# A change to a kernel

A Trainium2 kernel in raw Bass. Each change is traced through the code before it is run; then its result is given, and at the end why.

## The inputs

From the reference program:

~~~python
D_MODEL = 1024
BATCH = 1
SEQ = 512
DEPTH = 2
HEAD_DIM = 64
ROT_DIM = HEAD_DIM // 4
ROPE_THETA = 500000.0
A_GROUPS = ((128, 1), (512, 4), (2048, 16))
A_HEADS = 8
B_HEADS = D_MODEL // (2 * HEAD_DIM)
D_FF = ((8 * D_MODEL // 3 + 255) // 256) * 256
CONV_WIDTH = 3
Q_BLOCK = 128
N_A_LAYERS = DEPTH // 2
N_B_LAYERS = DEPTH - N_A_LAYERS
NORM_EPS = 1e-6
SUBLN_EPS = 1e-5
NEG_INF = -1e30
kernel_name = "yoco_dilated_diffattn_convffn_block"
~~~

The reference program's inputs, by name, type and shape:

~~~text
x: float32 [1, 512, 1024]
c: float32 [1, 1024]
positions: int32 [1, 512]
mod_mix_w: float32 [2, 1024, 3072]
mod_mix_b: float32 [2, 3072]
mod_ffn_w: float32 [2, 1024, 3072]
mod_ffn_b: float32 [2, 3072]
norm_pre_mix: float32 [2, 1024]
norm_post_mix: float32 [2, 1024]
norm_pre_ffn: float32 [2, 1024]
norm_post_ffn: float32 [2, 1024]
ffn_w_gate: float32 [2, 1024, 2816]
ffn_w_up: float32 [2, 1024, 2816]
ffn_conv_w: float32 [2, 3, 2816]
ffn_conv_b: float32 [2, 2816]
ffn_w_down: float32 [2, 2816, 1024]
a_w_qkv: float32 [1, 1024, 4608]
a_w_o: float32 [1, 512, 1024]
kv_norm: float32 [1024]
kv_mod_w: float32 [1024, 2048]
kv_mod_b: float32 [2048]
b_w_k: float32 [1024, 1024]
b_w_v: float32 [1024, 1024]
b_w_q: float32 [1, 1024, 1024]
b_lambda_q1: float32 [1, 64]
b_lambda_k1: float32 [1, 64]
b_lambda_q2: float32 [1, 64]
b_lambda_k2: float32 [1, 64]
b_subln: float32 [1, 128]
b_w_o: float32 [1, 1024, 1024]
~~~

## The kernel

This version passes the check below. Parts that the changes do not touch are left out, as marked.

~~~python
import math
from contextlib import ExitStack
import numpy as np
import concourse.bass as bass
from concourse import mybir
F32 = mybir.dt.float32
F32R = mybir.dt.float32r
BF16 = mybir.dt.bfloat16
I32 = mybir.dt.int32
ALU = mybir.AluOpType
ACT = mybir.ActivationFunctionType
AX = mybir.AxisListType
P = 128
# ... lines 14 to 22 left out
CLASSES = 4
# ... lines 24 to 27 left out
        self.stream, self.k, self.step, self.before = stream, k, step, before
# ... lines 29 to 39 left out
    def done(self, sig, ahead=0):
        return self._number(sig, ahead, 1)
    def here(self, sig, ahead=0):
        event = self.n.get(sig.stream, 0) + ahead
        return sig.sems[event % sig.k], sig.step
    def at(self, stream, k):
        assert self.turn is None or self.per.get(stream, 0) % k == 0, (stream, k)
        return self.n.get(stream, 0) % k
    def passed(self, stream, events=1):
        self.n[stream] = self.n.get(stream, 0) + events
# ... lines 50 to 71 left out
def yoco_trunk(nc, x, c, positions, mod_mix_w, mod_mix_b, mod_ffn_w, mod_ffn_b,
# ... lines 73 to 76 left out
    _, T, D = x.shape
    FF = ffn_w_gate.shape[2]
    DT = D // P
    FT = FF // P
    NT = T // P
    A_INNER = a_w_o.shape[1]
    PAIRS = A_INNER // P
# ... lines 84 to 88 left out
    WARM, WARM_START = 24, 8
    assert (T, D, NT) == (512, 1024, CLASSES) and FT == 22 and PAIRS == 4 and HEADS_B == 8
    MIX, FFN, KV = (0, 3 * DT), (6 * DT, 9 * DT), 12 * DT
    NMOD = 14 * DT
    C_ROW, PRE_MIX, POST_MIX, PRE_FFN, POST_FFN, KVN = 0, DT, 3 * DT, 5 * DT, 7 * DT, 9 * DT
    NVEC = 10 * DT
    CONV = 4 * FT
    with ExitStack() as ctx:
# ... lines 97 to 99 left out
        raw = sb("raw", [P, 3, 1024])
        whi = sb("whi", [P, 3, 1024], F32R)
        wlo = sb("wlo", [P, 3, 1024], F32R)
        mraw = sb("mraw", [P, 2, DT // 2, 2 * P])
        macc = sb("macc", [P, DT, P])
        identf = sb("identf", [P, P])
# ... lines 106 to 123 left out
        tmp = sb("tmp", [P, 4, T])
# ... lines 125 to 134 left out
        with ffn_mem:
            hhi = sb("hhi", [P, DT, T], F32R, ffn_mem)
            hlo = sb("hlo", [P, DT, T], F32R, ffn_mem)
            ghi = sb("ghi", [P, FT, T], F32R, ffn_mem)
            glo = sb("glo", [P, FT, T], F32R, ffn_mem)
        with l0_mem:
            sb("h_area0", [P, 2 * DT, T], F32, l0_mem)
            qhi, qlo, khi0, klo0 = (sb(name, [P, 3, T], F32R, l0_mem) for name in ("qhi", "qlo", "khi0", "klo0"))
            vA = sb("vA", [P, 3, NT, A_INNER], F32, l0_mem)
# ... lines 144 to 146 left out
            oA = sb("oA", [P, PAIRS, NT, P], F32, l0_mem)
            masks = sb("masks", [P, (6 * CLASSES + 2) * P], BF16, l0_mem)
        with ExitStack() as o_mem:
            ohi = sb("ohi", [P, PAIRS, T], F32R, o_mem)
            olo = sb("olo", [P, PAIRS, T], F32R, o_mem)
# ... lines 152 to 185 left out
        buffers_a = token_buffers("a", 8 * 1024)
# ... lines 187 to 193 left out
        ps = pb("ps", [P, 8, T])
# ... lines 195 to 211 left out
        def signal(name, stream, k=1, step=1, before=0):
            return Signal(nc, ctx, name, stream, k, step, before)
        w_landed = signal("w_landed", "chunk", 3, 16)
        hi_ready = signal("hi_ready", "chunk")
        lo_ready = signal("lo_ready", "chunk")
        chunk_used = signal("chunk_used", "chunk")
        acc_free = signal("acc_free", "bank", 3)
        t_ready = signal("t_ready", "tjob")
        t_free = signal("t_free", "tjob", 2)
# ... lines 221 to 223 left out
        maxed = signal("maxed", "unit")
# ... lines 225 to 230 left out
        o_rms = signal("o_rms", "unit1")
        o_normed = signal("o_normed", "unit1")
        roped = signal("roped", "rope")
# ... lines 234 to 239 stand in the diff
        qk_heads = signal("qk_heads", "gsplit")
        qk_rests = signal("qk_rests", "gsplit")
        o_turned = signal("o_turned", "ojob")
        o_split = signal("o_split", "ojob")
# ... lines 244 to 248 left out
        y_done = signal("y_done", "ydone")
# ... lines 250 to 254 left out
        u_ready = signal("u_ready", "tok")
# ... lines 256 to 267 left out
        s_chain = signal("s_chain", "schain")
# ... lines 269 to 293 left out
        m_known = signal("m_known", "m_known")
        m0_summed = signal("m0_summed", "m0_summed")
        stored = signal("stored", "stored", 1, 16)
# ... lines 297 to 302 stand in the diff
            return slice(j * P, (j + 1) * P)
        def by_class(ap):
            return ap.rearrange("p (i c) -> p c i", c=CLASSES)
        def classed(ap):
            return ap.rearrange("p (c i) -> p c i", c=CLASSES)
# ... lines 308 to 311 left out
        def _(sp):
            at = Count(sp)
            def load(src, cols=P):
                sp.wait_ge(*at.done(lo_ready, -3))
                k = src.shape[1]
                dst = raw[:, at.at("chunk", 3), 0:k * cols].rearrange("p (k n) -> p k n", n=cols)
                sp.dma_start(dst, src).then_inc(*at.here(w_landed))
                at.passed("chunk")
            def load_rows(w, kt):
                for k in range(kt):
                    sp.wait_ge(*at.done(lo_ready, -3))
                    sp.dma_start(raw[:, at.at("chunk", 3), :], w[k * P:(k + 1) * P, :]).then_inc(*at.here(w_landed))
                    at.passed("chunk")
            def columns(w, start, cols=P):
                return w[:, bass.ds(start, cols)].rearrange("(k p) n -> p k n", p=P)
            sp.dma_start(rows[C_ROW:C_ROW + DT, 0, :], c[0].rearrange("(r n) -> r n", n=P)).then_inc(*at.here(vec_landed))
            for dst, src in ((PRE_MIX, norm_pre_mix), (POST_MIX, norm_post_mix), (PRE_FFN, norm_pre_ffn), (POST_FFN, norm_post_ffn)):
                sp.dma_start(rows[dst:dst + 2 * DT, 0, :], src.rearrange("l (r n) -> (l r) n", n=P)).then_inc(*at.here(vec_landed))
            sp.dma_start(rows[KVN:KVN + DT, 0, :], kv_norm.rearrange("(r n) -> r n", n=P)).then_inc(*at.here(vec_landed))
# ... lines 331 to 340 stand in the diff
                    sp.dma_start(mstart[:, j], mod_mix_w[0][k0:k0 + D // 2, col:col + 4 * P].rearrange("(k p) n -> p k n", p=P)).then_inc(mods_landed[j].sems[0], 16)
                for n in (2 * half, 2 * half + 1):
                    load_values(0, n)
            def load_pair(pair):
                for g, w in KINDS:
                    load(columns(a_w_qkv[0][:, (g * 3 + w) * A_INNER:(g * 3 + w + 1) * A_INNER], pair * P))
            load_pair(0)
            for g in (1, 2):
                for n in range(DT // 2):
# ... lines 350 to 355 stand in the diff
                    load(columns(ffn_w_gate[layer], ft * P))
                    load(columns(ffn_w_up[layer], ft * P))
                for ft in range(FT):
# ... lines 359 to 371 left out
            for t in range(NT):
                sp.wait_ge(*at.done(x_new))
                sp.dma_start(out[0][t * P:(t + 1) * P, :], x_tok[:, t, :]).then_inc(*at.here(stored))
                at.passed("tok")
                at.passed("stored")
            sp.wait_ge(*at.done(stored, -1))
        @block.tensor
        def _(pe):
            at = Count(pe)
            def product(out_, w, rhs_hi, rhs_lo, first, last):
                slot, cols = w
# ... lines 383 to 385 left out
            def project(rhs, k0, k1, ksteps=DT, first=True, last=True, stride=P, col0=0, done=True, open_=True):
                bank = acc[at.at("bank", 3)]
                slot = at.at("chunk", 3)
                if open_:
                    if first:
                        pe.wait_ge(*at.done(acc_free, -3))
                    pe.wait_ge(*at.done(lo_ready))
                for k in range(k0, k1):
                    mm = product(bank[:], (slot, slice(k * stride + col0, k * stride + col0 + P)), rhs[0](k), rhs[1](k),
                                 first and k == 0, last and k == ksteps - 1)
                if done:
                    mm.then_inc(*at.here(chunk_used))
# ... lines 398 to 400 left out
            def keep_warm(n, bank=None):
                for _ in range(n):
                    pe.matmul((pv_acc if bank is None else bank), identb[:], causal[:], start=True, stop=True)
# ... lines 404 to 424 left out
            def spread_gain(diag):
                pe.wait_ge(*at.done(diag_ready))
                at.passed("diag")
                bank = job()
                job_done(pe.matmul(bank, onesf[:], diag, start=True, stop=True))
            def token_products(hi, lo, slot, t, k, first, last):
                for w, part in ((whi, hi), (wlo, hi), (whi, lo)):
                    for half in range(2):
                        mm = pe.matmul(ps[:, 2 * t + half, :], part[:, k, tile_cols(t)], w[:, slot, half * 512:half * 512 + 512],
                                       start=(first and w is whi and part is hi), stop=(last and part is lo))
                return mm
            def enter(sources, order):
                norms = len(set(order))
                banks, slots = [], []
# ... lines 439 to 442 left out
                def half(b, h, k0=0, k1=DT):
                    cols = slice(2 * P * h, 2 * P * h + 2 * P)
                    hi, lo = sources[b]
                    for k in range(k0, k1):
                        mm = product(banks[b][:, cols], (slots[b], slice(k * P, (k + 1) * P)), hi(k)[:, cols], lo(k)[:, cols],
                                     k == 0, k == DT - 1)
                    return mm
                for h in range(2):
                    seen = -1
                    for n, b in enumerate((0, 2, 1) if norms > 1 else (0, 1, 2)):
# ... lines 453 to 457 left out
                        last = norms > 1 and b == 2 and h == 1
                        mm = half(b, h, 0, DT - 1 if last else DT)
# ... lines 460 to 471 left out
            def turn_x(t):
                pe.wait_ge(*at.done(u_ready, t | 1))
                pe.wait_ge(*at.done(x_rms, t))
                for k in range(DT):
                    col = (k % 2) * 2 * P + (t % 2) * P
                    ins = pe.matmul(ps[:, t // 2 * 4 + k // 2, col:col + P], x_tok[:, t, tile_cols(k)], rdiag[:, t, :],
                                    start=True, stop=True)
                ins.then_inc(*at.here(x_turned, t))
            def token_stage(hi, lo, kt, diags=None, gated=False, norms=True, turn_last=None, lead=1):
# ... lines 481 to 498 left out
                for k in range(kt - 3):
                    if k >= lead:
                        operands(k)
                    for t in range(2 if k < lead else 0, NT):
                        mm = token_products(hi, lo, at.at("chunk", 3), t, k, k == 0, False)
                    mm.then_inc(*at.here(chunk_used))
                    at.passed("chunk")
                slots = [(at.n["chunk"] + b) % 3 for b in range(3)]
                for t in range(NT):
                    for b in range(3):
                        if t == 0:
                            operands(kt - 3 + b, b)
                        mm = token_products(hi, lo, slots[b], t, kt - 3 + b, kt == 3 and b == 0, b == 2)
# ... lines 512 to 515 left out
                    if t < NT - 1:
                        mm.then_inc(*at.here(y_done))
                        at.passed("ydone")
                at.passed("chunk", 3)
                if norms:
                    turn_x(1)
                    pe.wait_ge(*at.done(u_ready, 2))
# ... lines 523 to 554 left out
            def values_chunk(g, c, between=None):
                pe.wait_ge(*at.done(lo_ready))
                if g == 0:
                    pe.wait_ge(*at.done(h_ready, 2 * c + 1))
                slot = at.at("chunk", 3)
                for t in range(NT):
                    if t == 2 and between is not None:
                        between()
                    if g and c == 0:
                        pe.wait_ge(*at.done(v_out, t - NT))
# ... lines 565 to 573 stand in the diff
                mm.then_inc(*at.here(chunk_used))
                at.passed("chunk")
                if c == DT // 2 - 1:
                    at.passed("vout", NT)
            def pair_columns(first, n):
                at.passed("mod", 2 * n)
                pe.wait_ge(*at.done(m_summed, -1))
                columns_of([macc[:, 2 * ((first + j) % 4) + half, :] for j in range(n) for half in range(2)])
# ... lines 582 to 585 left out
            for k in range(DT):
                if k < 4:
                    pe.wait_ge(*at.done(t_free, -1 - k % 2))
# ... lines 589 to 602 left out
            def part(half):
                h = tiles(hhi, hlo)
                bank = ps[:, at.at("abank", 2), :]
                slot = at.at("chunk", 3)
                if half == 0:
                    pe.wait_ge(*at.done(pair_free, -2))
                    pe.wait_ge(*at.done(lo_ready))
                for k in range(half * DT // 2, (half + 1) * DT // 2):
                    mm = product(bank, (slot, slice(k * P, (k + 1) * P)), h[0](k), h[1](k), k == 0, k == DT - 1)
                if half:
                    mm.then_inc(*at.here(chunk_used))
                    at.passed("chunk")
                    at.passed("abank")
            def first_pair():
                for s in range(6):
                    if s < 2:
                        pe.wait_ge(*at.done(v_out, s - NT))
                    part(0)
                    part(1)
            def attend_pair(proj, pair):
                def group_scores(hh, g, cls, passes):
                    r = slice(hh * HEAD_DIM, (hh + 1) * HEAD_DIM)
                    for n in passes:
# ... lines 626 to 628 left out
                        mm = pe.matmul(out_, q[r, g, tile_cols(cls)], k[r, g, keys], start=(n == 0 and (g == 0 or (g, hh) == (1, 1))),
                                       stop=(n == 2), skip_group_check=True)
                    return mm
                def scores_pair(p):
                    if p:
                        pe.wait_ge(*at.done(maxed, 2 * p - 1))
                    for wide, close in ((0, 1), (1, 0)):
                        for n in range(3):
                            group_scores(wide, 0, p, (n,))
                            if wide and n == 0:
                                pe.wait_ge(*at.done(close_done, p))
                            for g in (1, 2):
                                mm = group_scores(close, g, p, (n,))
                        mm.then_inc(*at.here(ps_ready if wide else close_done, p))
                def turn_prob(p, hh):
                    pe.wait_ge(*at.done(exped, 2 * p + hh))
                    src = head_prob(p, hh, proj)
                    turn_tiles([src[:, tile_cols(e)] for e in range(4)])
                    turn_tiles([src[:, tile_cols(e)] for e in (4, 5)])
                def values(p, hh, back):
                    pe.wait_ge(*at.done(t_free, back))
                    pe.wait_ge(*at.done(t_free, back + 1))
                    pe.wait_ge(*at.done(o_out, 2 * p + hh - 1))
# ... lines 652 to 666 stand in the diff
                    scores_pair(0)
                    part(0)
                    part(1)
                    for p in range(CLASSES):
                        turn_prob(p, 0)
                        part(p % 2 if p < 3 else 1)
                        turn_prob(p, 1)
                        values(p, 0, -4)
                        if p < CLASSES - 1:
                            scores_pair(p + 1)
                            part(1 - p % 2)
                            values(p, 1, -2)
                            part(p % 2)
                    pair_columns((6, 8, 12)[pair], (2, 4, 2)[pair])
                    values(3, 1, -3)
# ... lines 682 to 707 stand in the diff
            for g in (1, 2):
                for c in range(DT // 2):
                    values_chunk(g, c)
                    if (g, c) in ((1, 2), (2, 1), (2, 3)):
                        pair_columns({(1, 2): 0, (2, 1): 2, (2, 3): 4}[g, c], 2)
# ... lines 713 to 724 stand in the diff
                for n in range(2 * FT):
                    if n > 2:
                        project(h, 0, DT)
# ... lines 728 to 739 left out
            def head_body(attend, proj, back):
                hk, hq = tiles(khi, klo), tiles(hhi, hlo)
                units = 0
                for s in range(7):
# ... lines 744 to 761 left out
                    if attend and s < 4:
                        n = s
                        L = (n + 1) * P
                        sc = scores_of(s, proj)
                        pe.wait_ge(*at.done(exped, -1 if proj or s == 0 else -2))
# ... lines 767 to 770 left out
                        for comp in range(2):
                            mm = pe.matmul(sc[:, comp, n * P:L], identb[:], causal[:, 3 * P:T], start=False, stop=True)
                        mm.then_inc(*at.here(s_ready))
# ... lines 774 to 782 left out
                    if attend and 3 <= s <= 6:
                        n = s - 3
                        pe.wait_ge(*at.done(t_free, -2 if s < 6 else -1))
                        pe.wait_ge(*at.done(o_out, n - units - 1))
                        for e in range(n + 1):
                            mm = pe.matmul(pv_acc[:, 0:P], aprobT[:, tile_cols(e)], vA1[:, e, :], start=(e == 0), stop=(e == n))
                        mm.then_inc(*at.here(pv_ready, n - units))
# ... lines 790 to 795 left out
            with at.loop(HEADS_B - 2, chunk=3, bank=3, tjob=6, unit=4, unit1=4, turnover=1):
# ... lines 797 to 800 left out
                turn_tiles([osb1[:, t, :] for t in range(NT)])
            token_stage(ohi1, olo1, HEADS_B, (tmp[:, 0, :], tmp[:, 1, :]), turn_last=turn_last_of_b, lead=2)
            ffn(4, False)
# ... lines 804 to 812 stand in the diff
                act.wait_ge(*at.done(t_ready))
                return turned[at.at("tjob", 2)]
            def job_read(ins):
                ins.then_inc(*at.here(t_free))
                at.passed("tjob")
            def spread_gain(half):
                bank = job_ready()
                job_read(act.activation(gb[:, half * T:half * T + T], bank, ACT.Copy))
            def junk(j):
                return tmp[:, 2 * j:2 * j + 2, :].rearrange("p a n -> p (a n)")
            def token_stage(kt, buffers, norms, diags=False):
# ... lines 824 to 836 left out
                def square_y(t):
                    act.wait_ge(*(at.done(chunk_used, 2 - split[0]) if t == NT - 1 else at.done(y_done, t)))
# ... lines 839 to 848 left out
                def fronts(pair, norm, ahead=0):
                    pre, shift = norm[1:]
                    act.wait_ge(*at.done(x_turned, 2 * pair + 1))
                    act.wait_ge(*at.done(n_ready, ahead - 2))
                    slot = (at.n.get("norm", 0) + ahead) % 2
# ... lines 854 to 856 left out
                    ins.then_inc(*at.here(full_front, ahead))
                def heads(pair, norm):
                    hi, slot = norm[0], at.n.get("norm", 0) % 2
# ... lines 860 to 902 left out
            act.wait_ge(*at.done(t_free))
# ... lines 904 to 914 left out
            for t in range(2):
                act.activation(xn0[:, t, :], x_tok[:, t, :], ACT.Copy, scale=X_RMS[:, t:t + 1]).then_inc(*at.here(x_scaled))
                at.passed("x_scaled")
            for k in range(DT):
# ... lines 919 to 921 left out
                act.activation(classed(z0[:, k, :]), by_class(ps[:, 4 + k % 4, :]), ACT.Copy).then_inc(*at.here(z_out, k))
            at.passed("tjob", 8)
            def h_head(k, whole):
                gain, shift = presc[:, k:k + 1], modc[:, MIX[0] + k:MIX[0] + k + 1]
                act.wait_ge(*at.done(m_known, k // 4))
                if whole:
                    act.wait_ge(*at.done(h_ready, k - 3))
                    act.activation(tmp[:, k % 3, :], z0[:, k, :], ACT.Identity, scale=gain, bias=shift)
                act.activation(hhi[:, k, :], z0[:, k, :], ACT.Identity, scale=gain, bias=shift).then_inc(*at.here(h_hi, k))
            def values_chunk(g, c):
# ... lines 932 to 938 stand in the diff
                at.passed("chunk")
                split_head()
            h_head(0, True)
            h_head(1, True)
            split_head(1)
            h_head(2, True)
            h_head(3, True)
            split_head(2)
            act.wait_ge(*at.done(angles_ready))
            for dst, j in ((sinT, 0), (cosT, 1)):
                act.activation(classed(dst[:]), by_class(ang[:, j, :]), ACT.Sin).then_inc(*at.here(sines_ready))
# ... lines 950 to 963 left out
            def read_head_of_o(dst, natural, scale=None):
                bank = job_ready()
                src = classed(bank[:]) if natural is not None else bank[:]
                func = dict(func=ACT.Copy) if scale is None else dict(func=ACT.Copy, scale=scale)
                act.activation(dst, src, **func).then_inc(*at.here(s_chain))
                at.passed("schain")
                at.passed("tjob")
            def head_of_qk(s):
                g, kind = KINDS[s]
                act.wait_ge(*at.done(roped))
                at.passed("rope")
# ... lines 975 to 984 stand in the diff
                    head_of_qk(s)
            def attend_pair(proj, pair):
                def exp(p, hh):
                    src = head_prob(p, hh, proj)
                    act.wait_ge(*at.done(maxed, 2 * p + hh))
                    act.activation(src, src, ACT.Exp, scale=-1.0, bias=nmax[:, hh, p % 2:p % 2 + 1],
                                   accum_out=den[:, p, hh:hh + 1]).then_inc(*at.here(exped, 2 * p + hh))
                def read_prob(hh):
                    for c0, c1 in ((0, 4 * P), (4 * P, 6 * P)):
                        bank = job_ready()
                        job_read(act.activation(probT[:, hh, c0:c1], bank[:, 0:c1 - c0], ACT.Copy))
                def normalised(p, hh):
                    act.wait_ge(*at.done(inv_ready, 2 * p + hh))
                    act.wait_ge(*at.done(pv_ready, 2 * p + hh))
# ... lines 999 to 1004 stand in the diff
                    chunk()
                    for p in range(CLASSES):
                        read_prob(0)
# ... lines 1008 to 1011 left out
                        read_prob(1)
                        normalised(p, 0)
                        if p < CLASSES - 1:
# ... lines 1015 to 1024 stand in the diff
                    at.passed("tjob")
# ... lines 1026 to 1050 stand in the diff
                    read_head_of_o(classed_o(ohi, PAIRS - 1), True)
            def classed_o(a, pair):
                return a[:, pair, :].rearrange("p (i c) -> p c i", c=CLASSES)
            act.preload_act_table(ACT.Exp)
            first_pair()
            for g in (1, 2):
                for c in range(DT // 2):
                    values_chunk(g, c)
# ... lines 1059 to 1065 stand in the diff
                    act.wait_ge(*at.done(chunk_used))
                    act.activation(tmp[:, 0, :], acc[at.at("bank", 3)], ACT.Identity,
                                   bias=convc[:, base + 3 * FT + ft:base + 3 * FT + ft + 1],
                                   scale=convc[:, base + 2 * FT + ft:base + 2 * FT + ft + 1]).then_inc(*at.here(tap_ready))
                    at.passed("chunk")
                    split_head()
                    act.wait_ge(*at.done(acc_free))
                    act.activation(tmp[:, 1, :], tmp[:, 0, :], ACT.Gelu_apprx_tanh).then_inc(*at.here(gelu_ready))
                    act.wait_ge(*at.done(acc_free, 1))
                    act.activation(ghi[:, ft, :], tmp[:, 2, :], ACT.Copy).then_inc(*at.here(g_hi))
# ... lines 1076 to 1084 left out
                for ft in range(FT):
                    feature_tile(ft)
                    if layer == 0 and ft in (12, 13):
                        table = (cosT, sinT)[ft - 12]
                        act.activation(by_class(tmp[:, 3, :]), classed(table[:]), ACT.Copy).then_inc(*at.here(table_natural))
                        act.wait_ge(*at.done(table_natural))
                        act.activation(table[:], tmp[:, 3, :], ACT.Copy).then_inc(*at.here(table_natural, 1))
# ... lines 1092 to 1096 left out
            def head_body(attend, proj, back, head):
                units = 0
                def read_v():
                    act.wait_ge(*at.done(chunk_used))
                    act.activation(vB1, acc[at.at("bank", 3)][:], ACT.Copy).then_inc(*at.here(acc_free))
                for s in range(7):
# ... lines 1103 to 1107 left out
                    if attend and s < 4:
                        n, u = s, s % 2
                        L = (n + 1) * P
                        act.wait_ge(*at.done(maxed))
# ... lines 1112 to 1156 left out
        def _(dve):
# ... lines 1158 to 1162 left out
            def split_rest(ahead=2):
                slot = (at.n.get("chunk", 0) + ahead) % 3
# ... lines 1165 to 1173 left out
            def gain_diagonal(set_, half, diag):
                gains = postg[:, set_ * DT + 4 * half:set_ * DT + 4 * half + 4]
                dve.tensor_tensor(diag.rearrange("p (a b) -> p a b", a=4),
                                  identf[:].rearrange("p (a b) -> p a b", a=1).to_broadcast([P, 4, P]),
                                  gains.rearrange("p (a b) -> p a b", b=1).to_broadcast([P, 4, P]),
                                  ALU.mult).then_inc(*at.here(diag_ready))
                at.passed("diag")
# ... lines 1181 to 1276 left out
            def post_gain(set_, col, gain):
                chain(dve.tensor_tensor(postg[:, set_ * DT:(set_ + 1) * DT], modc[:, col + 2 * DT:col + 3 * DT],
                                        vcol[:, gain:gain + DT], ALU.mult))
# ... lines 1280 to 1421 left out
            def mod_halves(n):
                for _ in range(n):
                    pair, half = divmod(halves_done[0], 2)
                    mod_half(macc, pair % 4, half)
                    halves_done[0] += 1
            def pair_columns(first, n):
                mod_columns(mod_column(first), 2 * n)
# ... lines 1429 to 1432 left out
            def rest_of_chunk():
                at.passed("chunk")
                split_rest()
# ... lines 1436 to 1449 left out
            def attend_pair(proj, pair):
                def maxima(p):
                    dve.wait_ge(*at.done(ps_ready, p))
                    for hh in range(2):
                        dve.tensor_tensor_reduce(head_prob(p, hh, proj), head_scores(hh), head_mask(p, hh), -1.0, 3e38,
                                                 ALU.add, ALU.min, nmax[:, hh, p % 2:p % 2 + 1]).then_inc(*at.here(maxed, 2 * p + hh))
                def inverses(p):
                    for hh in range(2):
                        dve.wait_ge(*at.done(exped, 2 * p + hh))
                        dve.reciprocal(rden[:, p, hh:hh + 1], den[:, p, hh:hh + 1]).then_inc(*at.here(inv_ready, 2 * p + hh))
                def rest_of_o(n, bank):
                    dve.wait_ge(*at.done(s_chain))
                    at.passed("schain")
                    hi, lo = (a[:, n, :].rearrange("p (i c) -> p c i", c=CLASSES) for a in (ohi, olo))
                    return dve.tensor_tensor(lo, classed(bank), hi.bitcast(F32), ALU.subtract)
                if proj:
# ... lines 1466 to 1487 left out
                    inverses(3)
# ... lines 1489 to 1492 left out
                        rest_of_qk(s)
                    rest_of_chunk()
                    at.passed("tjob", 4 * CLASSES)
# ... lines 1496 to 1514 stand in the diff
                    job_read(rest_of_o(PAIRS - 1, job_ready()))
            first_pair()
            for step in range(4, 12):
                values_chunk(step)
            pair_columns(4, 2)
            for pair in range(PAIRS):
                if pair == PAIRS - 1:
# ... lines 1522 to 1532 stand in the diff
            def ffn(layer, pairs, start, gain):
                def tap(t, ft):
                    col = layer * CONV + t * FT + ft
                    return convc[:, col:col + 1]
                def feature_tile(ft):
# ... lines 1538 to 1554 left out
                    dve.wait_ge(*at.done(chunk_used))
                    if ft:
                        dve.wait_ge(*at.done(g_ready, -1))
                    dve.tensor_tensor(tmp[:, 2, :], bank, tmp[:, 1, :], ALU.mult).then_inc(*at.here(acc_free))
# ... lines 1559 to 1564 left out
                    dve.tensor_tensor(glo[:, ft, :], tmp[:, 2, :], ghi[:, ft, :].bitcast(F32), ALU.subtract).then_inc(*at.here(g_ready))
                    at.passed("ff")
                    if ft == SPREADS[0] - 1:
                        if layer:
                            dve.wait_ge(*at.done(t_free, -1))
# ... lines 1570 to 1588 left out
            def rest_of_o(head):
                bank = job_ready()
                dve.wait_ge(*at.done(s_chain))
                at.passed("schain")
                hi, lo = (a[:, bass.ds(head, 1), :].rearrange("p a n -> p (a n)") for a in (ohi1, olo1))
                job_read(dve.scalar_tensor_tensor(lo, bank[:], small[:, SUBG:SUBG + 1], hi.bitcast(F32), ALU.mult, ALU.subtract))
            def join(n):
                L = (n + 1) * P
# ... lines 1597 to 1603 left out
            def head_body(attend, proj, back, head):
                units = 0
                for s in range(8):
                    if attend and 1 <= s <= 3:
                        join(s - 1)
                    if attend and s < 4:
                        L = (s + 1) * P
# ... lines 1611 to 1692 left out
            def token_stage(norms):
                def of_y(t):
                    pool.wait_ge(*at.done(y_summed, t))
                    rms(Y_RMS, Y_SUM, slice(t, t + 1)).then_inc(*at.here(y_rms, t))
                def of_x(t):
                    pool.wait_ge(*at.done(x_summed, t))
                    chain(rms(X_RMS, X_SUM, slice(t, t + 1)))
                    pool.tensor_scalar(rdiag[:, t, :], identf[:], X_RMS[:, t:t + 1], None, ALU.mult).then_inc(*at.here(x_rms, t))
                for t in range(NT):
                    of_y(t)
                    if norms:
                        of_x(t)
                at.passed("tok", NT)
                if norms:
                    at.passed("tokx", NT)
# ... lines 1708 to 1783 left out
~~~

## The check

Each version is built for the chip and then run in the instruction-level simulator with its race detector on. The run must end, and the outputs must be finite and agree with the reference within bounds. A version can fail by a data race, a semaphore race, a deadlock, NaN or inf, wrong values, a read of memory that it has not written, or a refusal by the build. The simulator fills memory that was never written with NaN and refuses most reads of bytes that still belong to an earlier tile.

## Change 1, to the kernel above

~~~diff
--- before.py
+++ after.py
@@ -234,6 +234,7 @@
         pair_free = signal("pair_free", "abank", 2)
         ps_ready = signal("ps_ready", "punit")
         close_done = signal("close_done", "punit")
+        v_landed = signal("v_landed", "vchunk", 2, 16)
         v_ready = signal("v_ready", "vtok")
         v_out = signal("v_out", "vout")
         inv_ready = signal("inv_ready", "unit")
@@ -297,6 +298,8 @@
         KINDS = [(g, w) for g in range(3) for w in (1, 0)]
         VECS, TABLES, ROWS = 6, 7, 6
         V_HALVES = (0, 0, 1, 1, 1, 1, 2, 2, 1, 1, 2, 0)
+        def value_cols(g):
+            return (PAIRS if g == 0 else PAIRS - 1) * P
         def mod_column(pair):
             return FFN[0] + 2 * pair if pair < 12 else MIX[0] + 2 * DT + 2 * (pair - 12)
         def tile_cols(j):
@@ -331,10 +334,23 @@
             sp.dma_start(x_tok[:], x[0].rearrange("(t p) d -> p t d", p=P)).then_inc(*at.here(x_landed))
             def load_values(g, n):
                 sp.wait_ge(*at.done(lo_ready, -3))
-                src = a_w_qkv[0][2 * n * P:(2 * n + 2) * P, (g * 3 + 2) * A_INNER:(g * 3 + 3) * A_INNER]
-                sp.dma_start(raw[:, at.at("chunk", 3), :].rearrange("p (k n) -> p k n", n=A_INNER),
+                first, cols = (g * 3 + 2) * A_INNER, value_cols(g)
+                src = a_w_qkv[0][2 * n * P:(2 * n + 2) * P, first:first + cols]
+                sp.dma_start(raw[:, at.at("chunk", 3), 0:2 * cols].rearrange("p (k n) -> p k n", n=cols),
                              src.rearrange("(k p) n -> p k n", p=P)).then_inc(*at.here(w_landed))
                 at.passed("chunk")
+            def load_last_values(c):
+                sp.wait_ge(*at.done(lo_ready, -3))
+                for g in (1, 2):
+                    first = (g * 3 + 2) * A_INNER + (PAIRS - 1) * P
+                    src = a_w_qkv[0][4 * c * P:(4 * c + 4) * P, first:first + P].rearrange("(k p) n -> p k n", p=P)
+                    dst = raw[:, at.at("chunk", 3), :].rearrange("p (k g n) -> p k g n", k=4, g=2)[:, :, g - 1, :]
+                    if g == 1:
+                        sp.dma_start(dst, src).then_inc(*at.here(v_landed))
+                    else:
+                        sp.dma_start(dst, src).then_inc(*at.here(w_landed))
+                at.passed("chunk")
+                at.passed("vchunk")
             for half in range(2):
                 for j in range(4 * half, 4 * half + 4):
                     col, k0 = half * 4 * P + (D if j % 4 > 1 else 0), j % 2 * (D // 2)
@@ -350,6 +366,8 @@
                     load_values(g, n)
             for pair in range(1, PAIRS):
                 load_pair(pair)
+            for half in range(2):
+                load_last_values(half)
             load_rows(a_w_o[0], PAIRS)
             def load_ffn(layer):
                 def gate_up(ft):
@@ -565,9 +583,9 @@
                         if g == 1 and t < 2:
                             pe.wait_ge(*at.done(pair_free, t - 2))
                     for k in (2 * c, 2 * c + 1):
-                        w = slice(k % 2 * A_INNER, k % 2 * A_INNER + A_INNER)
+                        w = slice(k % 2 * value_cols(g), (k % 2 + 1) * value_cols(g))
                         for n, (a, b) in enumerate(((hhi, whi), (hhi, wlo), (hlo, whi))):
-                            mm = pe.matmul(ps[:, t, :], a[:, k, tile_cols(t)], b[:, slot, w], start=(k == 0 and n == 0), stop=(k == DT - 1 and n == 2))
+                            mm = pe.matmul(ps[:, t, 0:value_cols(g)], a[:, k, tile_cols(t)], b[:, slot, w], start=(k == 0 and n == 0), stop=(k == DT - 1 and n == 2))
                     if c == DT // 2 - 1 and t < NT - 1:
                         mm.then_inc(*at.here(v_ready))
                         at.passed("vtok")
@@ -652,15 +670,38 @@
                     cols = slice(hh * HEAD_DIM, (hh + 1) * HEAD_DIM)
                     vcols = slice(pair * P + hh * HEAD_DIM, pair * P + (hh + 1) * HEAD_DIM)
                     wide, close = [vA[:, 0, e, vcols] for e in range(4)], [vA[:, g, p, vcols] for g in (1, 2)]
+                    if not proj:
+                        pe.wait_ge(*at.done(v_out, p - NT))
                     for e, v in enumerate(close + wide if hh else wide + close):
                         mm = pe.matmul(pv_acc[:, cols], probT[:, hh, tile_cols(e)], v, start=(e == 0), stop=(e == 5))
                     mm.then_inc(*at.here(pv_ready, 2 * p + hh))
-                def turn_o(n):
-                    pe.wait_ge(*at.done(o_split, -1))
+                def turn_o(n, bank):
                     for t in range(NT):
-                        ins = pe.transpose(ps[:, 1, tile_cols(t)], oA[:, n, t, :], identf[:])
+                        ins = pe.transpose(ps[:, bank, tile_cols(t)], oA[:, n, t, :], identf[:])
                     ins.then_inc(*at.here(o_turned))
                     at.passed("ojob")
+                def last_values(p):
+                    if p:
+                        pe.wait_ge(*at.done(v_out, p - 1 - NT))
+                    else:
+                        pe.wait_ge(*at.done(lo_ready))
+                        pe.wait_ge(*at.done(lo_ready, 1))
+                    for k in range(DT):
+                        slot = (at.n["chunk"] + k // 4) % 3
+                        w = slice(k % 4 * 2 * P, (k % 4 + 1) * 2 * P)
+                        for n, (a, b) in enumerate(((hhi, whi), (hhi, wlo), (hlo, whi))):
+                            mm = pe.matmul(ps[:, 0, 0:2 * P], a[:, k, tile_cols(p)], b[:, slot, w], start=(k == 0 and n == 0), stop=(k == DT - 1 and n == 2))
+                        if p == NT - 1 and k % 4 == 3:
+                            mm.then_inc(*at.here(chunk_used, k // 4))
+                    if p < NT - 1:
+                        mm.then_inc(*at.here(v_ready))
+                        at.passed("vtok")
+                    else:
+                        at.passed("chunk", 2)
+                def lead_of_a(t, k):
+                    pe.wait_ge(*at.done(lo_ready, k))
+                    pe.wait_ge(*at.done(o_split, k - 3 if t else -1))
+                    token_products(ohi, olo, (at.n["chunk"] + k) % 3, t, k, k == 0, False)
                 at.passed("gsplit", 6)
                 pe.wait_ge(*at.done(qk_rests, -1))
                 if proj:
@@ -682,26 +723,44 @@
                 else:
                     for b in range(2):
                         pe.wait_ge(*at.done(pair_free, -1 - b))
+                    at.passed("vout", NT)
                     scores_pair(0)
-                    turn_o(0)
+                    last_values(0)
                     scores_pair(1)
-                    for p in range(CLASSES):
-                        keep_warm(1, ps[:, 0, :])
-                        turn_prob(p, 0)
-                        if p:
-                            values(p - 1, 1, -5 if p == 3 else -4)
-                        else:
-                            keep_warm(2, ps[:, 0, :])
-                        turn_prob(p, 1)
-                        if p < CLASSES - 2:
-                            scores_pair(p + 2)
-                        values(p, 0, -4)
-                        if p < CLASSES - 2:
-                            turn_o(p + 1)
-                        elif p == CLASSES - 2:
-                            pair_columns(14, 2)
-                    keep_warm(2, ps[:, 0, :])
+                    turn_prob(0, 0)
+                    last_values(1)
+                    turn_prob(0, 1)
+                    values(0, 0, -4)
+                    scores_pair(2)
+                    values(0, 1, -2)
+                    turn_prob(1, 0)
+                    last_values(2)
+                    turn_prob(1, 1)
+                    last_values(3)
+                    values(1, 0, -4)
+                    scores_pair(3)
+                    pair_columns(14, 2)
+                    values(1, 1, -3)
+                    turn_prob(2, 0)
+                    turn_o(0, 1)
+                    turn_o(1, 0)
+                    turn_prob(2, 1)
+                    values(2, 0, -4)
+                    pe.wait_ge(*at.done(maxed, 7))
+                    turn_o(2, 4)
+                    lead_of_a(1, 0)
+                    values(2, 1, -2)
+                    turn_prob(3, 0)
+                    lead_of_a(1, 1)
+                    for diag in (tmp[:, 2, :], tmp[:, 3, :]):
+                        spread_gain(diag)
+                    turn_prob(3, 1)
+                    lead_of_a(1, 2)
+                    values(3, 0, -6)
+                    lead_of_a(0, 0)
+                    lead_of_a(0, 1)
                     values(3, 1, -2)
+                    lead_of_a(0, 2)
                 at.passed("unit", 2 * CLASSES)
                 at.passed("punit", CLASSES)
             first_pair()
@@ -713,12 +772,39 @@
             pe.wait_ge(*at.done(v_out, -1))
             for pair in range(PAIRS):
                 attend_pair(pair < PAIRS - 1, pair)
-            for b in range(2):
-                pe.wait_ge(*at.done(pair_free, -1 - b))
-            def turn_last_of_a():
+            def output_of_a():
+                slots = [(at.n["chunk"] + k) % 3 for k in range(PAIRS)]
+                def products(t, k):
+                    return token_products(ohi, olo, slots[k], t, k, k == 0, k == PAIRS - 1)
                 pe.wait_ge(*at.done(o_out, -1))
                 turn_tiles([oA[:, PAIRS - 1, t, :] for t in range(NT)])
-            token_stage(ohi, olo, PAIRS, (tmp[:, 2, :], tmp[:, 3, :]), turn_last=turn_last_of_a)
+                last_bank = at.at("tjob", 2)
+                early, late = (3, 2) if last_bank else (2, 3)
+                pe.wait_ge(*at.done(t_free, -2))
+                products(early, 0)
+                products(early, 1)
+                pe.wait_ge(*at.done(t_free, -1))
+                products(late, 0).then_inc(*at.here(chunk_used))
+                products(early, 2)
+                products(late, 1)
+                pe.wait_ge(*at.done(lo_ready, 3))
+                products(0, 3).then_inc(*at.here(y_done))
+                at.passed("ydone")
+                products(1, 3).then_inc(*at.here(y_done))
+                at.passed("ydone")
+                if late == 2:
+                    products(2, 2)
+                products(2, 3).then_inc(*at.here(y_done))
+                at.passed("ydone")
+                turn_x(0)
+                if late == 3:
+                    products(3, 2)
+                products(3, 3).then_inc(*at.here(chunk_used, 3))
+                at.passed("chunk", PAIRS)
+                turn_x(1)
+                pe.wait_ge(*at.done(u_ready, 2))
+                keep_warm(WARM, ps[:, 4, :])
+            output_of_a()
             def ffn(pairs, norms):
                 h = tiles(hhi, hlo)
                 enter((h, h, h), (0, 0, 0))
@@ -804,9 +890,12 @@
         @block.scalar
         def _(act):
             at = Count(act)
-            def split_head(ahead=2):
+            def split_head(ahead=2, values_too=False):
                 slot = (at.n.get("chunk", 0) + ahead) % 3
                 act.wait_ge(*at.done(w_landed, ahead))
+                if values_too:
+                    act.wait_ge(*at.done(v_landed))
+                    at.passed("vchunk")
                 act.wait_ge(*at.done(chunk_used, ahead - 3))
                 act.activation(whi[:, slot, :], raw[:, slot, :], ACT.Copy).then_inc(*at.here(hi_ready, ahead))
             def job_ready():
@@ -932,7 +1021,7 @@
                 if c == DT // 2 - 1:
                     for t in range(NT):
                         act.wait_ge(*at.done(v_ready if t < NT - 1 else chunk_used))
-                        act.activation(vA[:, g, t, :], ps[:, t, :], ACT.Copy).then_inc(*at.here(v_out))
+                        act.activation(vA[:, g, t, 0:value_cols(g)], ps[:, t, 0:value_cols(g)], ACT.Copy).then_inc(*at.here(v_out))
                         if t < NT - 1:
                             at.passed("vtok")
                         at.passed("vout")
@@ -975,10 +1064,10 @@
                 act.activation((khi0 if kind else qhi)[:, g, :], qkB[:, 2 * g + kind, :], ACT.Copy,
                                **(dict() if kind else dict(scale=SCORE_SCALE))).then_inc(*at.here(qk_heads))
                 at.passed("gsplit")
-            def chunk():
+            def chunk(values_too=False):
                 act.wait_ge(*at.done(chunk_used))
                 at.passed("chunk")
-                split_head()
+                split_head(2, values_too)
             def first_pair():
                 for s in range(6):
                     chunk()
@@ -999,6 +1088,7 @@
                     cols = slice(hh * HEAD_DIM, (hh + 1) * HEAD_DIM)
                     act.activation(oA[:, pair, p, cols], pv_acc[:, cols], ACT.Copy,
                                    scale=rden[:, p, hh:hh + 1]).then_inc(*at.here(o_out, 2 * p + hh))
+                last = pair == PAIRS - 2
                 if proj:
                     exp(0, 0)
                     exp(0, 1)
@@ -1015,10 +1105,10 @@
                             exp(p + 1, 0)
                             exp(p + 1, 1)
                             if p != 1:
-                                chunk()
+                                chunk(last and p == 2)
                             normalised(p, 1)
                             if p == 1:
-                                chunk()
+                                chunk(last)
                         if p == 2:
                             for s in range(5):
                                 head_of_qk(s)
@@ -1026,25 +1116,53 @@
                     head_of_qk(5)
                     normalised(3, 1)
                 else:
+                    def head_of_o(n, bank):
+                        act.wait_ge(*at.done(o_turned))
+                        act.activation(classed_o(ohi, n), classed(ps[:, bank, :]), ACT.Copy).then_inc(*at.here(s_chain))
+                        at.passed("schain")
+                        at.passed("ojob")
+                    def last_values(p):
+                        act.wait_ge(*(at.done(v_ready) if p < NT - 1 else at.done(chunk_used, 1)))
+                        act.activation(vA[:, 1:3, p, (PAIRS - 1) * P:PAIRS * P], ps[:, 0, 0:2 * P].rearrange("p (g n) -> p g n", g=2),
+                                       ACT.Copy).then_inc(*at.here(v_out))
+                        if p < NT - 1:
+                            at.passed("vtok")
+                        at.passed("vout")
                     exp(0, 0)
                     exp(0, 1)
-                    for p in range(CLASSES):
-                        read_prob(0)
-                        if p < CLASSES - 1:
-                            exp(p + 1, 0)
-                        if p:
-                            normalised(p - 1, 1)
-                        read_prob(1)
-                        if p < CLASSES - 1:
-                            exp(p + 1, 1)
-                        normalised(p, 0)
-                        if p < CLASSES - 1:
-                            act.wait_ge(*at.done(o_turned))
-                            act.activation(classed_o(ohi, p), classed(ps[:, 1, :]), ACT.Copy).then_inc(*at.here(s_chain))
-                            at.passed("schain")
-                            at.passed("ojob")
-                        if p == CLASSES - 2:
-                            at.passed("tjob")
+                    last_values(0)
+                    read_prob(0)
+                    exp(1, 0)
+                    last_values(1)
+                    read_prob(1)
+                    exp(1, 1)
+                    normalised(0, 0)
+                    normalised(0, 1)
+                    read_prob(0)
+                    exp(2, 0)
+                    last_values(2)
+                    read_prob(1)
+                    exp(2, 1)
+                    last_values(3)
+                    normalised(1, 0)
+                    at.passed("tjob")
+                    normalised(1, 1)
+                    read_prob(0)
+                    exp(3, 0)
+                    head_of_o(0, 1)
+                    read_prob(1)
+                    exp(3, 1)
+                    head_of_o(1, 0)
+                    normalised(2, 0)
+                    head_of_o(2, 4)
+                    chunk()
+                    normalised(2, 1)
+                    chunk()
+                    read_prob(0)
+                    spread_gain(0)
+                    spread_gain(1)
+                    read_prob(1)
+                    normalised(3, 0)
                     normalised(3, 1)
                 at.passed("unit", 2 * CLASSES)
                 if not proj:
@@ -1059,7 +1177,7 @@
             at.passed("tjob", 3)
             for pair in range(PAIRS):
                 attend_pair(pair < PAIRS - 1, pair)
-            token_stage(PAIRS, buffers_a, [(hhi, 1, FFN[0])], True)
+            token_stage(PAIRS, buffers_a, [(hhi, 1, FFN[0])])
             def ffn(layer, pairs):
                 def feature_tile(ft):
                     base = layer * CONV
@@ -1496,19 +1614,27 @@
                     pair_columns((6, 8, 12)[pair], (2, 4, 2)[pair])
                 else:
                     maxima(0)
+                    inverses(0)
                     maxima(1)
-                    for p in range(CLASSES):
-                        inverses(p)
-                        if p < 2:
-                            mod_halves(1)
-                        at.passed("tjob", 4)
-                        if p < CLASSES - 2:
-                            maxima(p + 2)
-                        if p < CLASSES - 1:
-                            rest_of_o(p, ps[:, 1, :]).then_inc(*at.here(o_split))
-                            at.passed("ojob")
-                        if p == CLASSES - 2:
-                            pair_columns(14, 2)
+                    mod_halves(1)
+                    inverses(1)
+                    maxima(2)
+                    mod_halves(1)
+                    inverses(2)
+                    maxima(3)
+                    at.passed("tjob", 8)
+                    pair_columns(14, 2)
+                    dve.wait_ge(*at.done(t_free, -1))
+                    post_gain(0, MIX[0], POST_MIX)
+                    for n, bank in enumerate((1, 0, 4)):
+                        rest_of_o(n, ps[:, bank, :]).then_inc(*at.here(o_split))
+                        at.passed("ojob")
+                    gain_diagonal(0, 0, tmp[:, 2, :])
+                    gain_diagonal(0, 1, tmp[:, 3, :])
+                    rest_of_chunk()
+                    rest_of_chunk()
+                    inverses(3)
+                    at.passed("tjob", 8 + 2)
                 at.passed("unit", 2 * CLASSES)
                 at.passed("punit", CLASSES)
                 if not proj:
@@ -1522,11 +1648,6 @@
                     pre_scale(1, FFN[0], PRE_FFN)
                     post_gain(1, FFN[0], POST_FFN)
                 attend_pair(pair < PAIRS - 1, pair)
-            dve.wait_ge(*at.done(t_free, -1))
-            post_gain(0, MIX[0], POST_MIX)
-            gain_diagonal(0, 0, tmp[:, 2, :])
-            gain_diagonal(0, 1, tmp[:, 3, :])
-            at.passed("tjob", 2)
             token_stage(PAIRS, buffers_a, [(hhi, hlo, 1, FFN[0])])
             def mod_start(pair):
                 return MIX[1] + 2 * pair if pair < 12 else KV + 2 * (pair - 12)
~~~

### Trace

1. Hunks in order.
- Signals: `v_landed`, stream `vchunk`, two semaphores, step 16.
- `value_cols(g)`: 512 for g 0, 384 for g 1 and 2.
- SP: narrower `load_values`; new `load_last_values(c)`, two DMAs into one `raw` slot; two such chunks before `a_w_o`.
- PE `values_chunk`: 384 columns for g 1 and 2.
- PE last pair: `values` waits `v_out`; `turn_o(n, bank)` into banks 1, 0, 4; `last_values(p)` in bank 0; `lead_of_a` in banks 0 to 3; a new straight-line order.
- PE `output_of_a` replaces `token_stage` for the first layer.
- ACT: `split_head` with `values_too`; narrower vA copies; `chunk(last)`; new last-pair order; `token_stage` without diags.
- DVE: new last-pair order; post gain and diagonals moved inside it, two `rest_of_chunk` added.

2. Loads. `load_last_values` views the 1024 columns of a slot as k 4 × g 2 × n 128. g = 1 increments `v_landed`, g = 2 increments `w_landed`. PE reads `slice(k % 4 * 2 * P, ...)`, which is 256 columns per k holding both groups, so the layout agrees. Narrow chunks leave columns 768 to 1023 of a slot as earlier full chunks wrote them; `split_head` reads those bytes, which are written, and no product uses them.

3. Does the `values_too` split hit the right chunk? Number pair 2's six chunks 0 to 5, the last values 6 and 7, and `a_w_o` 8 to 11. ACT's `chunk()` at s passes to s + 1 and splits s + 3. PE finishes s = 3 at the end of p = 1 and s = 4 in p = 2. `chunk(last)` at p = 1 therefore splits 6, and `chunk(last and p == 2)` splits 7. The calls for p odd lie partly in unprinted lines 1008 to 1011, but six chunks fit only this count. Both `v_landed` waits match.

4. vA columns 384 to 511 of groups 1 and 2: ACT's `last_values(p)` writes `vA[:, 1:3, p, 384:512]` from `ps[:, 0, 0:256]`, a PSUM read into SBUF, which ScalarE may do. PE advances `vout` by 4 first, so `at.done(v_out, p - NT)` is event p of the new four. `values(0, 0)` waits event 0 and `values(3, 0)` event 3, before the first read.

5. Bank 0. `last_values(1)` waits `v_out` 0, and so on up to p = 3. `turn_o(1, 0)` carries no wait of its own: is `last_values(3)` read by then? `values(1, 1, -3)` waits `o_out` 2, from `normalised(1, 0)`, which ACT issues after its `last_values(3)`; the Trainium skill's PSUM page calls the ScalarE queue strict FIFO. Bank 4 is guarded by `at.done(maxed, 7)` if it is a score bank (its map is unprinted). Banks 0 and 1 under `lead_of_a(0, k)` wait `o_split` -1, which covers all three turns.

6. Transpose jobs. PE: jobs 0–3 and 4–7 for p 0 and 1, 8 the columns, 9–12 for p 2, 13–14, spreads 15–16, then 17–18. ACT: eight reads, one passed, 9–12, 13–14, spreads 15–16, 17–18. DVE: 8, one of its own, then 8 + 2, making 19. The backs agree: `values(1, 1, -3)` at n = 9 gives 6 and 7; `values(3, 0, -6)` at n = 19 gives 13 and 14; `values(3, 1, -2)` gives 17 and 18.

7. Cycles inside the last pair. PE's `scores_pair(2)` needs `maxed` 3, from DVE `maxima(1)`, which follows `inverses(0)` on `exped` 0 and 1; ACT runs both exps first. PE's job 10 needs DVE's columns, which follow `maxima(3)` and thus `scores_pair(3)`, issued earlier by PE. `lead_of_a(1, 1)` needs chunk 9: ACT's first `chunk()` precedes `normalised(2, 1)`, and DVE reaches `rest_of_chunk` after `head_of_o(2, 4)`. `spread_gain` job 15 needs 13, which ACT reads after its second `chunk()`. All of these advance. Whether head_prob or `gb` shares bytes with `tmp` stands in unprinted lines.

8. `chunk_used` accounting. It is `signal("chunk_used", "chunk")`, k = 1, step 1: `here` returns one semaphore whatever `ahead` is, so a chunk counts only if one increment is issued for it. Printed code keeps this: `part` one per chunk, `values_chunk` one, and `last_values` two (k = 3 and k = 7 of p = 3) for `at.passed("chunk", 2)`. After those, the count relative to chunk 0 is 8.

9. `output_of_a` ends with `at.passed("chunk", PAIRS)`, four chunks. Its increments: `products(late, 0).then_inc(*at.here(chunk_used))`, making 9, and `products(3, 3).then_inc(*at.here(chunk_used, 3))`, making 10. `products(late, 1)`, `products(2, 2)`, `products(3, 2)` and `products(early, 2)` have none. The `y_done` increments go to another semaphore. `token_products` contains no `then_inc`, and `lead_of_a` drops the result of its call. Do the branches on `late` add any? They contain bare calls only. So four chunks pass with two increments.

10. Who waits for the missing two? Slot reuse for chunk 11 needs event 8, count 9, which is met. ACT's `square_y(t)` for t = 3 waits `at.done(chunk_used, 2 - split[0])`. With kt = 4, one chunk is passed before the last three, so this names chunk 11 and asks for count 12 (the bookkeeping of `split` is partly unprinted, but token 3's finish is chunk 11). The count stops at 10.

11. Can a later chunk supply the rest? PE's next `chunk_used` increment comes in `ffn`, after `turn_x(1)`, which waits `at.done(u_ready, t | 1)`, event 3, and after `u_ready` 2. Token 3's `u_ready` needs ACT's sum of squares of y 3, which stands behind the wait. PE waits on ACT's result and ACT on PE's count. Even past that point, each later `chunk_used` wait would be two short.

12. Weighing. The value split, job numbers and bank reuse hold on the printed lines. The aliasing of `tmp` and `gb` is open, only a possible fault. The shortage of two increments is independent of the schedule: ACT is expected to stop at token 3 of the first output stage with `chunk_used` two below its target, and PE in `turn_x(1)`. A deadlock is forecast as the first failure.

Verdict before the run: it deadlocks (chance of passing: 6 in 100).

### Result

The version deadlocked.

~~~text
DeadlockException: Deadlock detected!
simulate(): machine quiescent with 13 timeline(s) still parked — deadlock:
  Core 0: ACT waits for PE, PE waits for DVE, DVE waits for ACT.
  The program has branches, so an instruction said to be still to come may never run.
  Core 0: ACT is stuck at I-8124 (EventSemaphore, just before kernel.py:930): chunk_used (Sem105) is 40 and must be >= 42. PE I-2911 (Matmult, kernel.py:403) would add 1, but comes 114 instructions after I-2792, where PE is stuck; 148 more instructions would add to it.
  Core 0: PE is stuck at I-2792 (EventSemaphore, just before kernel.py:401): n_ready (Sem155) is 0 and must be >= 1. DVE I-10226 (TensorTensor, kernel.py:1341) would add 1, but comes 11 i
~~~

## Trying a fix

Steps 9 and 10 found this fault: ACT is stuck with `chunk_used` at 40 against 42. PE, however, is parked on `n_ready`, beyond `turn_x(1)`. The repair owes one increment at the last product of `a_w_o` chunks 1 and 2, in either branch on `late`.

~~~diff
--- before.py
+++ after.py
@@ -787,5 +787,5 @@
                 products(late, 0).then_inc(*at.here(chunk_used))
                 products(early, 2)
-                products(late, 1)
+                products(late, 1).then_inc(*at.here(chunk_used, 1))
                 pe.wait_ge(*at.done(lo_ready, 3))
                 products(0, 3).then_inc(*at.here(y_done))
@@ -794,10 +794,10 @@
                 at.passed("ydone")
                 if late == 2:
-                    products(2, 2)
+                    products(2, 2).then_inc(*at.here(chunk_used, 2))
                 products(2, 3).then_inc(*at.here(y_done))
                 at.passed("ydone")
                 turn_x(0)
                 if late == 3:
-                    products(3, 2)
+                    products(3, 2).then_inc(*at.here(chunk_used, 2))
                 products(3, 3).then_inc(*at.here(chunk_used, 3))
                 at.passed("chunk", PAIRS)
~~~

Exactly one branch on `late` runs, so four passed chunks now get four increments, 38 to 42, each after the last product that reads its slot. ACT can then square token 3, and later slot reuse counts agree. The risk is in what the deadlock hid: unprinted token bookkeeping that `token_stage` may have done for PE, and numerical results. The last pair already ran through, which weighs in favour of passing. Chance of passing: 87 in 100.

The patched version passed the check.

The run confirms that one increment per passed chunk clears the deadlock and that nothing behind it fails in the simulator; the patched version was not run on a chip. The patch cures the fault and gives up no part of the change. `late` has one value in a build, so only one of the two branch edits was exercised. The feared loss of token bookkeeping, a guess at left-out lines, did not show.

## Why change 1 failed

The rule is counting in the code: a stream that passes four chunks owes four increments on its one semaphore, and `ahead` adds nothing. Before the change, the loop of `token_stage` issued an increment beside each `at.passed("chunk")`. Its last three chunks likely had theirs in left-out lines.

A chip would stall too: the increments are not in the program (not run). The Trainium skill's page "Debugging Trainium Hangs" lists an unsatisfiable set of semaphore waits among the usual causes.

The trace in hindsight. The forecast of a deadlock was right. Steps 9 and 10 decided it; the relative counts 10 and 12, with 30 chunks before, are the message's two totals.

Step 11 is false where it says that `turn_x(1)` "waits `at.done(u_ready, t | 1)`, event 3". The value of 1 | 1 is 1, and the wait after it is for event 2, so token 3 holds up neither. Step 12's "PE in `turn_x(1)`" falls with it: PE got as far as a wait on `n_ready`, which DVE signals, and by the message DVE waits for ACT: the cycle closes there.

Steps 3 and 10 leaned partly on left-out lines; the message's target agrees with step 10. The open doubt about `tmp` and `gb` gave no failure in the patched version's simulator run.

To carry over. When a loop that signals once per chunk is unrolled into hand-ordered products, count the increments actually issued on every branch against the number given to `at.passed`, since an `ahead` argument does not make one increment count for several.
